# A change to a kernel

A Trainium2 kernel in raw Bass. Each change is traced through the code before it is run; then its result is given, and at the end why.

## The inputs

From the reference program:

~~~python
D_MODEL = 1024
BATCH = 1
SEQ = 512
DEPTH = 1
DEC_BATCH = 8
DEC_SEQ = 1
PAST_LEN = 4096
PAGE_SIZE = 128
A_GROUPS = 4
A_GROUP_W = 128
A_WIDTH = A_GROUPS * A_GROUP_W
CHUNK = 128
B_HEADS = 8
B_HEAD_DIM = 64
B_WIDTH = B_HEADS * B_HEAD_DIM
MOBA_BLOCK = 256
MOBA_TOPK = 3
Q_CHUNK = 8
MIX_WIDTH = A_WIDTH + B_WIDTH
IN_WIDTH = 3 * A_WIDTH + 4 * B_WIDTH
SPLIT_AT = (A_WIDTH, 2 * A_WIDTH, 3 * A_WIDTH, 3 * A_WIDTH + B_WIDTH,
            3 * A_WIDTH + 2 * B_WIDTH, 3 * A_WIDTH + 3 * B_WIDTH)
EPS = 1e-6
NEG = -1e30
kernel_name = "hymba_sgu_moba_alibi_step"
_drawn_inputs = setup_inputs
def setup_inputs(seed: int = 0) -> dict:
    key = jax.random.key(seed)
    ks = jax.random.split(key, 16)
    n_pages = PAST_LEN // PAGE_SIZE
    n_used = DEC_BATCH * n_pages
    n_phys = (n_used * 5 + 3) // 4
    perm = jax.random.permutation(ks[0], n_phys)
    page_table = perm[:n_used].reshape(DEC_BATCH, n_pages).astype(jnp.int32)
    nrm = jax.random.normal
    return {
        "x_prompt": nrm(ks[1], (BATCH, SEQ, D_MODEL), jnp.float32),
        "x_sample": nrm(ks[2], (DEC_BATCH, DEC_SEQ, D_MODEL), jnp.float32),
        "cache_k": nrm(ks[3], (DEPTH, n_phys, PAGE_SIZE, B_HEADS, B_HEAD_DIM), jnp.float32),
        "cache_v": nrm(ks[4], (DEPTH, n_phys, PAGE_SIZE, B_HEADS, B_HEAD_DIM), jnp.float32),
        "page_table": page_table,
        "g_pre": 1.0 + 0.05 * nrm(ks[5], (DEPTH, D_MODEL), jnp.float32),
        "w_in": nrm(ks[6], (DEPTH, D_MODEL, IN_WIDTH), jnp.float32) * D_MODEL ** -0.5,
        "sgu_gain": 1.0 + 0.05 * nrm(ks[7], (DEPTH, A_GROUPS, A_GROUP_W), jnp.float32),
        "sgu_w": nrm(ks[8], (DEPTH, A_GROUPS, CHUNK, CHUNK), jnp.float32) * CHUNK ** -0.5,
        "sgu_b": 1.0 + 0.1 * nrm(ks[9], (DEPTH, A_GROUPS, CHUNK), jnp.float32),
        "g_branch_a": 1.0 + 0.05 * nrm(ks[10], (DEPTH, A_WIDTH), jnp.float32),
        "g_branch_b": 1.0 + 0.05 * nrm(ks[11], (DEPTH, B_WIDTH), jnp.float32),
        "w_out": nrm(ks[12], (DEPTH, MIX_WIDTH, D_MODEL), jnp.float32) * MIX_WIDTH ** -0.5,
        "g_post": 1.0 + 0.05 * nrm(ks[13], (DEPTH, D_MODEL), jnp.float32),
    }
def setup_inputs(seed=0):
    import zlib
    import numpy as np
    out = dict(_drawn_inputs(seed))
    spreads = {}
    factors = {}
    for name, (base, spread) in spreads.items():
        noise = np.random.default_rng([zlib.crc32(name.encode()), seed]).standard_normal(out[name].shape)
        drawn = base * np.exp(spread * noise) if base else spread * noise
        out[name] = __import__('jax').numpy.asarray(drawn.astype(out[name].dtype))
    for name, factor in factors.items():
        out[name] = (out[name] * factor).astype(out[name].dtype)
    return out
~~~

## The kernel

This version passes the check below. Parts that the changes do not touch are left out, as marked.

~~~python
import concourse.bass as bass
import concourse.mybir as mybir
from contextlib import ExitStack
F32 = mybir.dt.float32
BF16 = mybir.dt.bfloat16
I32 = mybir.dt.int32
U32 = mybir.dt.uint32
ALU = mybir.AluOpType
ACT = mybir.ActivationFunctionType
AX = mybir.AxisListType
P = 128
D = 1024
KC = D // P
SEQ = 512
NT = SEQ // P
B = 8
H, HD = 8, 64
W = 512
G = 4
PAST = 4096
PAGE = 128
NPAGE = PAST // PAGE
BLK = 256
NB = PAST // BLK
TOP = 3
SQUARED = {"pj": ("va",), "spj": ("va", "ga")}
ROWS = PAGE // 2
EPS = 1e-6
SCALE = HD ** -0.5
NEG = -1e30
RING = 2048
SLOPES = [2.0 ** -(h + 1) for h in range(H)]
CHUNKS = ["k", "q", "v", "u", "va", "ga", "gb"]
COL = {"u": 0, "va": 1, "ga": 2, "q": 3, "k": 4, "v": 5, "gb": 6}
SUMS = 6
PARTS = 4
ROWSETS = NT + 4
ATT = [(2 * p + e, i) for p in range(H // 2) for i in range(NT) for e in range(2)]
def v_queue(b, k):
    if b < B - 1:
        return "POOL" if k == TOP - 1 else "SP"
    return ("SP", "POOL", "ACT")[k]
def make_plan():
    last = QUARTERS - 1
    lanes, spans, needs, rank = {}, {}, {}, {}
    def lane(eng, name, priority):
        lanes[eng, name] = []
        rank[eng, name] = priority
    def add(eng, name, s, lasts, *deps):
        lanes[eng, name].append(s)
        spans[eng, s] = lasts
        needs[eng, s] = deps
# ... lines 53 to 57 left out
    def project(s, lasts, *deps):
        add("PE", "project", s, lasts, *deps)
# ... lines 60 to 82 left out
    def total(x, squared):
        s = ("tot", x)
        add("PE", "sample" if x == "a" else "score", s, 0.2, ("ACT", squared))
        add("DVE", "sample" if x == "a" else "tail", s, 0.2, ("PE", s))
        add("POOL", "tiny", s, 1.0, ("DVE", s))
    def kt(t):
        add("PE", "side", ("kt", t), 0.5, ("ACT", ("pj", 0, t)))
        add("ACT", "side", ("kt", t), 0.6, ("PE", ("kt", t)))
    def sg(t):
        add("PE", "side", ("sg", t), 1.05, ("DVE", ("pj", 4, t)))
        add("DVE", "groups", ("sg", t), 1.3, ("PE", ("sg", t)))
        add("ACT", "squares", ("sq", 0, t), 0.8, ("DVE", ("sg", t)))
        if t == NT - 1:
            add("POOL", "root", ("root", 0), 1.2, ("ACT", ("sq", 0, t)))
# ... lines 97 to 106 left out
    for c in range(len(CHUNKS)):
        spj(c)
        name = CHUNKS[c]
        for t in range(NT):
            first = [("Q", ("w", c, WP - 1))] if c else [("DVE", ("xn", t))]
            for x in range(QUARTERS):
                s = ("pj", c, t) if x == last else ("pj0", c, t, x)
                landed = [("Q", ("w0", x))] if (c, t) == (0, 0) else []
                if t == NT - 1 and x == 0:
                    landed.append(("PE", ("spj", c)))
                project(s, TILE_US / QUARTERS, *(first if x == 0 else []), *landed)
            deps = [("PE", ("pj", c, t))]
            lasts = 0.6
            if name == "va":
                lasts = 2.6
                if t >= 2:
                    deps.append(("PE", ("sg", t - 2)))
            if name in ("ga", "gb"):
                lasts = 0.65
                if name == "ga" and t < 2:
                    deps.append(("PE", ("sg", NT - 2 + t)))
                if (name == "ga") == (t >= 2):
                    deps.append(("DVE", ("pj", 5, t - 2 if name == "ga" else t + 2)))
            if c == 0:
                deps.append(("POOL", ("xn", t)))
            if name == "q":
                add("DVE", "norm", ("pj", c, t), 0.7, *deps, ("ACT", ("rr",)))
# ... lines 134 to 169 left out
    def turn_y(t):
        for half in range(2):
            project(("yt", t, half), 0.5, ("DVE", ("pj", 6, t)))
            add("DVE", "out", ("yt", t, half), 0.7, ("PE", ("yt", t, half)))
    def out(t, half):
        for x in range(QUARTERS):
            s = ("op", t, half) if x == last else ("op0", t, half, x)
            project(s, TILE_US / QUARTERS, *([("DVE", ("yt", t, 1)), ("Q", ("w", 7 + half, WP - 1))] if x == 0 else []))
        add("ACT", "evacuate", ("op", t, half), 0.8, ("PE", ("op", t, half)))
        add("DVE", "out", ("op", t, half), 0.8, ("ACT", ("op", t, half)), ("ACT", ("res", 0)))
        if half == 1:
            add("POOL", "root", ("op", t, 1), 1.0, ("DVE", ("op", t, 1)))
            add("DVE", "scale", ("opf", t), 1.3, ("POOL", ("op", t, 1)), ("ACT", ("res", NT)))
            add("SP", "rows", ("yrow", t), 0.5, ("DVE", ("opf", t)))
# ... lines 184 to 191 left out
    for u in range(len(ATT) // 2 + 1):
# ... lines 193 to 202 left out
        if u >= 1:
# ... lines 204 to 207 left out
            if i == NT - 1:
                s = ("po", h)
                add("ACT", "turn", s, 0.7, ("PE", ("pv", h, i)))
                late.append(h)
        if u < len(ATT) // 2:
            for a in (2 * u, 2 * u + 1):
# ... lines 214 to 225 left out
    for b in range(B):
        for n in range(NB):
            deps = [("DVE", ("ex", b - 1, PARTS - 1))] if b else []
            if n >= FLIGHT:
                deps.append(("Q", ("k", b, n - FLIGHT)))
            add("POOL", "load", ("ld", b, n), 1.25, *deps)
            add("Q", "key", ("k", b, n), KEY_US, ("POOL", ("ld", b, n)))
            deps = [("Q", ("k", b, n))]
            if n < SUMS and b:
                deps.append(("DVE", ("sr", b - 1)))
            if n >= SUMS:
                deps.append(("PE", ("gs", b, (n - SUMS) // 4)))
            add("DVE", "gate", ("ks", b, n), 0.75, *deps)
        if b == 0:
# ... lines 240 to 260 left out
        for hh in range(2):
            free = [("PE", (f"pv{hh}", b - 1))] if b else []
            landed.append([])
            for k in range(TOP):
                eng = v_queue(b, k)
                more = [("POOL", ("ld", b + 1, NB - 1))] if eng == "POOL" and b < B - 1 else []
                add(eng, "fetch", ("fetch", b, hh, k), 7.0, ("DVE", ("pg", b)), *free, *more)
                add("Q", "value", ("v", b, hh, k), 1.8, (eng, ("fetch", b, hh, k)))
                landed[hh].append(("Q", ("v", b, hh, k)))
        for hh in range(2):
            s = (f"pv{hh}", b)
# ... lines 272 to 311 left out
    while True:
        best = None
        for x, line in lanes.items():
# ... lines 315 to 318 left out
            if eng == "PE" and bank(s):
                kind, size, _ = bank(s)
                if len(banks[kind]) >= size:
                    deps.append(banks[kind][-size])
                    if s[0] == "qq":
                        deps.append(banks[kind][1 - size])
            if any(d not in ends for d in deps):
                continue
# ... lines 327 to 351 left out
        if eng == "PE" and bank(s):
            banks[bank(s)[0]].append(bank(s)[2])
            if s[0] == "qq":
                banks["sb"].append(("DVE", ("qk", s[1] + 1, s[2])))
        clock[eng] = start + lasts
        ends[eng, s] = clock[eng] + {"Q": LANDS}.get(eng, 0.0)
        plan[eng].append(s)
        heads[x] += 1
    left = {x: line[heads[x]] for x, line in lanes.items() if heads[x] < len(line)}
    assert not left, left
    return plan
FLIGHT, WP, EARLY_SUMS, ROOT_HOLD, LANDS, LAST_MARGIN = 5, 4, 1.5, 3.0, 1.5, 0.3
PLAN_START = {"PE": 3.6, "ACT": 2.8, "DVE": 1.0, "POOL": 6.3, "SP": 18.0, "Q": 12.0}
LANDED = [(("x", 0), 4.3), (("x", 1), 10.5), (("x", 2), 12.5), (("x", 3), 14.5), (("xs",), 10.8), (("w", 1, WP - 1), 29.0),
          *[(("w0", x), 5.8 + 0.7 * x) for x in range(8)]]
TILE_US, KEY_US, LAG, MARGIN, SLACK, QUARTERS = 7.4, 1.65, 0.25, 0.6, 0.05, 8
DVE_LANES = "score norm scale out gate attention groups sample tail"
POOL_LANES = "root tiny load fetch"
def hymba_kernel(nc, x_prompt, x_sample, cache_k, cache_v, page_table, g_pre, w_in, sgu_gain, sgu_w,
                 sgu_b, g_branch_a, g_branch_b, w_out, g_post,
                 y_prompt, y_sample, k_prompt, v_prompt, k_sample, v_sample, sgu_v_sample):
    PLAN = make_plan()
    ORDER = PLAN
# ... lines 375 to 403 left out
    q_rows = nc.dram_tensor("q_rows", [B, W], F32, kind="Internal").ap()
    ctx = ExitStack()
    with ctx:
        def sb(name, shape, dt=F32):
            return ctx.enter_context(nc.sbuf_tensor(name, shape, dt))
        def pb(name):
            return ctx.enter_context(nc.psum_tensor(name, [P, 512], F32))
        def sem(name):
            return ctx.enter_context(nc.semaphore(name))
        K = sb("K", [P, NB, 2, W])
# ... lines 414 to 421 left out
        V = sb("V", [P, H * TOP, 2, HD])
# ... lines 423 to 482 left out
        MT = sb("MT", [H, B])
# ... lines 484 to 496 left out
        PA = [pb("PA0"), pb("PA1")]
        SB = [pb("SB0"), pb("SB1"), pb("SB2")]
        PO = pb("PO")
        DC = pb("DC")
        GB = pb("GB")
# ... lines 502 to 507 left out
        s_clear = sem("sample_rows_cleared")
        s_sums = sem("sum_over_quadrants_ready")
        s_pt = sem("page_table_loaded")
        s_ident = sem("identity_made")
        s_fold = sem("first_constants_made")
        s_const = sem("constants_made")
        s_k = [sem(f"k_block_loaded{n}") for n in range(NB)]
        s_v = [sem("v_rows_loaded0"), sem("v_rows_loaded1")]
        s_vp = [sem("v_rows_loaded_by_pool0"), sem("v_rows_loaded_by_pool1")]
        s_store = sem("stored")
        s_dve = sem("dve_done")
        s_act = sem("act_done")
        s_pool = sem("pool_done")
        s_ms = sem("mean_square_ready")
        s_mso = sem("mean_square_of_y_ready")
        s_across = sem("across_made")
        s_rs = sem("rstd_ready")
        pa_full = [sem("pa_full0"), sem("pa_full1")]
        pa_free = [sem("pa_free0"), sem("pa_free1")]
        sb_full = [sem("sb_full0"), sem("sb_full1"), sem("sb_full2")]
        sb_free = [sem("sb_free0"), sem("sb_free1"), sem("sb_free2")]
        dc_full, dc_free = sem("dc_full"), sem("dc_free")
        s_yT = sem("values_times_p_copied")
        s_ptused = sem("p_transposed_used")
        s_vns_stored = sem("vns_stored")
        s_sq = sem("out_squared")
        s_vn = sem("vn_ready")
        s_pmax = sem("prompt_max_ready")
        s_pexp = sem("prompt_exp_ready")
        s_ydone = sem("y_gated")
        s_vrow_stored = sem("v_rows_stored")
        s_krow_stored = sem("k_rows_stored")
        s_snr = sem("sn_ready")
        s_spr = sem("spread_ready")
        s_sel = sem("selection_ready")
        s_dsum = sem("k_rows_summed_by_dve")
        s_gs = sem("k_blocks_summed")
        s_gate = sem("block_sums_times_q")
        s_ext = sem("selected_k_times_q")
        s_scr = sem("selected_k_scored")
        s_mxr = sem("decode_max_ready")
        s_dgm = sem("max_diag_ready")
        s_pex = sem("decode_exp_ready")
        s_psm = sem("decode_sum_ready")
        s_obs = [sem("decode_rows_gathered0"), sem("decode_rows_gathered1")]
        s_tail = sem("tail_rows_loaded")
        s_ones = sem("ones_made")
        s_w0 = [sem(f"first_weights_loaded{x}") for x in range(QUARTERS)]
        s_diag = sem("rstd_diagonal_ready")
        s_qst = sem("q_rows_stored")
        s_qb = sem("q_row_spread")
        s_yas = sem("yas_ready")
        s_fin0 = sem("new_token_steps")
        s_sout = sem("sample_out_ready")
        s_vns = sem("vns_ready")
        s_xres = sem("x_residual_loaded")
        s_gpost = sem("g_post_loaded")
        s_xq = sem("sample_residual_loaded")
        s_yo = sem("y_tile_ready")
        s_fin = sem("fin_ready")
        s_pnT = sem("pnT_ready")
        block = ctx.enter_context(nc.Block())
        x_tile = [ya[:, 0:2, :], ya[:, 2:4, :], v[:, 0:2, :], v[:, 2:4, :]]
        def ones(rows, cols):
            return one[0:rows, :].broadcast_to([rows, cols])
        ptb = V[:, 0:2, :, :].rearrange("p a r d -> p (a r d)").bitcast(I32).rearrange("p (b n j) -> p b n j", b=B, j=2)
        xs_sb = ksum[:, 4:6, :].rearrange("p a b -> p (a b)")
        kq = ksum[:, :, :].rearrange("p s (x r d) -> p (s x) r d", x=4, r=2)
        sumq = ksum[:, 0, :]
        xres = [qT[:, 0:2, :], qT[:, 2:4, :], kT[:, 0:2, :], kT[:, 2:4, :]]
        stage = [pr[:, :, :], pT[:, :, :, :].rearrange("p a j q -> p a (j q)"), v[:, 2:4, :], vn[:, 0:2, :]]
        gpost = v[:, 0:2, :].rearrange("p a b -> p (a b)")
        diag = pr[:, 1, :]
        rrow = pT[:, 1, :, :].rearrange("p a q -> p (a q)")
        ws_rows = pr[:, 0, :].rearrange("p (g s) -> p g s", g=G)
        WCH = len(CHUNKS) + 2
        krow_t = [yb[:, t, :] for t in range(NT)]
        def w_src(c):
            if c < len(CHUNKS):
                o = COL[CHUNKS[c]] * W
                return w_in_v[:, :, o:o + W]
            return w_out_v[:, :, (c - len(CHUNKS)) * W:(c - len(CHUNKS) + 1) * W]
        def w_wait(eng, c):
            if c == 0:
                for x in range(QUARTERS):
                    eng.wait_ge(s_w0[x], 16)
            elif c % 2 == 0:
                eng.wait_ge(s_w[0], 16 * WP * (c // 2))
            else:
                eng.wait_ge(s_w[1], 16 * WP * (c // 2 + 1))
        def load_w(eng, c, x):
            kcs = slice(x * KC // WP, (x + 1) * KC // WP)
            eng.dma_start(wbuf[:, c % 2, kcs, :], w_src(c)[:, kcs, :]).then_inc(s_w[c % 2], 16)
        def pa_full_wait(eng, step):
            n = pa_use[step]
            eng.wait_ge(pa_full[n % 2], n // 2 + 1)
        def pa_evac_wait(eng, step):
            n = pa_use[step]
            eng.wait_ge(pa_free[n % 2], n // 2 + 1)
        def pa_begin(eng, step):
            n = pa_use[step]
            if n >= 2:
                eng.wait_ge(pa_free[n % 2], n // 2)
            return PA[n % 2]
        def sb_full_wait(eng, step):
            n = sb_use[step]
            eng.wait_ge(sb_full[n % 3], n // 3 + 1)
        def sb_evac_wait(eng, step):
            n = sb_use[step]
            eng.wait_ge(sb_free[n % 3], n // 3 + 1)
        def sb_begin(eng, step):
            n = sb_use[step]
            if n >= 3:
                eng.wait_ge(sb_free[n % 3], n // 3)
            return SB[n % 3]
        def sb_bank(step):
            return SB[sb_use[step] % 3]
        def sb_filled(ins, step):
            ins.then_inc(sb_full[sb_use[step] % 3], 1)
        def sb_emptied(ins, step):
            ins.then_inc(sb_free[sb_use[step] % 3], 1)
        ms_no, rs_no, mso_no = {}, {}, {}
        for s in ORDER["ACT"]:
            if s[0] in ("xn", "xs", "fin1", "sq") or (s[0] in ("pj", "spj") and CHUNKS[s[1]] in SQUARED[s[0]]):
                ms_no[s] = len(ms_no) + 1
        for s in ORDER["DVE"]:
            if s[0] == "op" and s[2] == 1:
                mso_no[s] = len(mso_no) + 1
        for s in ORDER["POOL"]:
            if s[0] in ("xn", "xs", "pj", "op", "tot", "spj", "root"):
                rs_no[s] = len(rs_no) + 1
        sq_use = {}
        for s in ORDER["ACT"]:
            if s[0] in ("op", "fop"):
                sq_use[s] = len(sq_use)
        dc_use = {}
        for s in ORDER["PE"]:
            if s[0] in ("sn", "bc", "mt", "mb", "pv0", "pv1", "fin0", "tot"):
                dc_use[s] = len(dc_use)
        def fetch_v(eng, b, hh, ranks, name):
            for k in ranks:
                for j in range(2):
                    regs = [eng.alloc_register(f"{name}{b}_{hh}_{k}_{j}_{i}") for i in range(H)]
                    row = TOP + 2 * k + j
                    eng.load(regs, selT[row:row + 1, b % 2, 0:H])
                    for h in range(hh, H, 2):
                        page = eng.snap(regs[h], min_val=0, max_val=n_phys - 1)
                        eng.dma_start(V[j * ROWS:(j + 1) * ROWS, h * TOP + k, :, :],
                                      v_pages[bass.ds(page, 1), :, :, h * HD:(h + 1) * HD]
                                      .rearrange("a p r d -> p (a r) d")).then_inc((s_vp if v_queue(b, k) == "POOL" else s_v)[hh], 16)
                    for r in regs:
                        eng.free_register(r)
        def sum_rows(eng, b, n):
            eng.wait_ge(s_k[n], 16 * (b + 1))
            if n < SUMS and b >= 1:
                eng.wait_ge(s_scr, b)
            if n in (4, 5) and b == 0:
                sb_full_wait(eng, ("xs",))
            if n >= SUMS:
                eng.wait_ge(s_gs, G * b + (n - SUMS) // 4 + 1)
            eng.tensor_tensor(ksum[:, n % SUMS, :], K[:, n, 0, :], K[:, n, 1, :], ALU.add).then_inc(s_dsum, 1)
        def wait_v(eng, b, hh):
            by_pool = sum(v_queue(x, k) == "POOL" for x in range(b + 1) for k in range(TOP))
            eng.wait_ge(s_v[hh], 16 * 4 * 2 * (TOP * (b + 1) - by_pool))
            if by_pool:
                eng.wait_ge(s_vp[hh], 16 * 4 * 2 * by_pool)
        def wait_v_free(eng, b, hh):
            if b >= 1:
                eng.wait_ge(dc_full, dc_use[(f"pv{hh}", b - 1)] + 1)
        @block.sync
        def _(sp):
            def load_x(t):
                sp.dma_start(x_tile[t], x_rows[t].rearrange("p (a b) -> p a b", a=2)).then_inc(s_xt[t], 16)
            load_x(0)
            for x in range(QUARTERS):
                kcs = slice(x * KC // QUARTERS, (x + 1) * KC // QUARTERS)
                sp.dma_start(wbuf[:, 0, kcs, :], w_src(0)[:, kcs, :]).then_inc(s_w0[x], 16)
            for t in range(1, NT):
                load_x(t)
            sp.dma_start(ws_rows, sgu_w.rearrange("l g t s -> t (l g) s")).then_inc(s_ws, 16)
            for x in range(WP):
                sp.wait_ge(s_k[x // 2], 16)
                load_w(sp, 1, x)
            for dst, src in ((gab[:, 0:4], g_branch_a.rearrange("l (k p) -> p (l k)", p=P)),
                             (gab[:, 4:8], g_branch_b.rearrange("l (k p) -> p (l k)", p=P)),
                             (sgub[:, :], sgu_b.rearrange("l g t -> t (l g)")),
                             (gain[:, :], sgu_gain.rearrange("l g c -> l (g c)").broadcast_to([P, W]))):
                sp.dma_start(dst, src, allow_slow_non_contiguous=True).then_inc(s_small, 16)
            for j in range(4):
                for dst, src in ((w00, sgu_w[:, j, 0, 0:1]), (b00, sgu_b[:, j, 0:1])):
                    sp.dma_start(dst[32 * j:32 * j + 32, :], src.broadcast_to([32, 1]),
                                 allow_slow_non_contiguous=True).then_inc(s_small, 16)
            sp.wait_ge(s_clear, 2)
            for j in range(4):
                sp.dma_start(gpostq[32 * j:32 * j + 32, :, :],
                             gpost_halves[:, :, j, :].broadcast_to([32, 2, P])).then_inc(s_xq, 16)
                sp.dma_start(xq[32 * j:32 * j + B, :, :], xs_halves[:, :, j, :]).then_inc(s_xq, 16)
            def store_rows(dst, src, done):
                for j in range(4):
                    sp.dma_start(dst[:, j * P:(j + 1) * P], src[32 * j:32 * j + B, :]).then_inc(done, 16)
            for s in PLAN["SP"]:
                kind = s[0]
                if kind == "krow":
                    t = s[1]
                    if t < NT:
                        pa_evac_wait(sp, ("pj", 0, t))
                        sp.dma_start(kp_rows[t], krow_t[t]).then_inc(s_krow_stored, 16)
                    else:
                        sb_evac_wait(sp, ("spj", 0))
                        store_rows(ks_rows, ks, s_krow_stored)
                elif kind == "vrow":
                    t = s[1]
                    if t < NT:
                        pa_evac_wait(sp, ("pj", 2, t))
                        sp.dma_start(vp_rows[t], v[:, t, :]).then_inc(s_vrow_stored, 16)
                    else:
                        sb_evac_wait(sp, ("spj", 2))
                        store_rows(vs_rows, vs, s_vrow_stored)
                elif kind == "vns":
                    sp.wait_ge(s_vns, 1)
                    store_rows(sv_rows, vns, s_vns_stored)
                elif kind == "qst":
                    sb_evac_wait(sp, ("spj", 1))
                    store_rows(q_rows, qs, s_qst)
                elif kind == "qb":
                    b = s[1]
                    if b == 0:
                        sp.wait_ge(s_qst, 16 * 4)
                    else:
                        sp.wait_ge(s_ext, b)
                    sp.dma_start(qb[:, :], q_rows[b:b + 1, :].broadcast_to([P, W])).then_inc(s_qb, 16)
                elif kind == "fetch":
                    b, hh, k = s[1:]
                    sp.wait_ge(s_sel, b + 1)
                    wait_v_free(sp, b, hh)
                    fetch_v(sp, b, hh, [k], "vs")
                elif kind == "obs":
                    b = s[1]
                    sp.wait_ge(dc_free, dc_use[("pv1", b)] + 1)
                    if b == 0:
                        sp.wait_ge(s_clear, 2)
                    for j in range(4):
                        sp.dma_start(obs[32 * j + b:32 * j + b + 1, :],
                                     osb[32 * j:32 * j + 1, b % 2, :]).then_inc(s_obs[b % 2], 16)
                elif kind == "tail":
                    sp.wait_ge(dc_free, dc_use[("pv1", B - 1)] + 1)
                    for j in range(4):
                        sp.dma_start(den[32 * j:32 * j + B, :], denr[:, :, 2 * j:2 * j + 2],
                                     allow_slow_non_contiguous=True).then_inc(s_tail, 16)
                elif kind == "yrow":
                    t = s[1]
                    for half in range(2):
                        sp.wait_ge(s_yo, 2 * t + half + 1)
                        sp.dma_start(y_rows[t][:, half * W:(half + 1) * W], xres[t][:, half, :]).then_inc(s_store, 16)
            sp.wait_ge(s_sout, 1)
            for j in range(2):
                sp.dma_start(ys_halves[:, :, j, :], xq[32 * j:32 * j + B, :, :]).then_inc(s_store, 16)
            sp.wait_ge(s_krow_stored, 16 * ROWSETS)
            sp.wait_ge(s_vns_stored, 16 * 4)
            sp.wait_ge(s_vrow_stored, 16 * ROWSETS)
            sp.wait_ge(s_store, 16 * (2 * NT + 4))
        @block.gpsimd
        def _(pool):
            n_pool = [0]
            def link(ins):
                n_pool[0] += 1
                ins.then_inc(s_pool, 1)
                pool.wait_ge(s_pool, n_pool[0])
            pool.dma_start(ptb.rearrange("p b n j -> p (b n j)"),
                           page_table.rearrange("(a b) n -> a (b n)", a=1).broadcast_to([P, B * NPAGE])).then_inc(s_pt, 16)
            link(pool.memset(ident[:, :], 0.0))
            pool.affine_select(out=ident[:, :], in_=ident[:, :], compare_op=ALU.not_equal, fill=1.0,
                               base=0, pattern=[[-1, P]], channel_multiplier=1).then_inc(s_ident, 1)
            link(pool.memset(hTs[:, :, :], 0.0))
            link(pool.memset(fold[:, :], 0.0))
            for j in range(3):
                link(pool.affine_select(out=fold[:, :], in_=fold[:, :], compare_op=ALU.not_equal, fill=1.0,
                                        base=-32 * j, pattern=[[-1, 32]], channel_multiplier=1))
            pool.affine_select(out=fold[:, :], in_=fold[:, :], compare_op=ALU.not_equal, fill=1.0,
                               base=-32 * 3, pattern=[[-1, 32]], channel_multiplier=1).then_inc(s_fold, 1)
            link(pool.memset(nhalf[:, :], -0.5))
            link(pool.iota(poff[:, :], [[0, 1]], base=0, channel_multiplier=1, allow_small_or_imprecise_dtypes=True))
            link(pool.tensor_scalar_add(poff[ROWS:P, :], poff[ROWS:P, :], -float(ROWS)))
            def make_kidx():
                pool.wait_ge(s_pt, 16)
                link(pool.tensor_copy(ptbf[:, :, :, :], ptb))
                for j in range(2):
                    p0 = j * ROWS
                    link(pool.tensor_scalar(kidx[p0:p0 + ROWS, :, :], ptbf[p0:p0 + ROWS, :, :, j], float(ROWS),
                                            poff[p0:p0 + ROWS, 0:1], ALU.mult, ALU.add))
                link(pool.memset(one[:, :], 1.0))
                link(pool.memset(win[:, :], 0.0))
                link(pool.memset(win[:, 31:32], 1.0))
                link(pool.memset(g128[:, :], 0.0))
                pool.memset(selw[:, :], 0).then_inc(s_ones, 1)
            def load_k(m):
                b, n = divmod(m, NB)
                pool.indirect_dma_start(K[:, n, :, :].rearrange("p r w -> p (r w)"), None, k_rows,
                                        bass.IndirectOffsetOnAxis(ap=kidx[:, b, n:n + 1], axis=0)
                                        ).then_inc(s_k[n], 16)
            def make_rstd(s, rows, col, n=1):
                if s[0] == "op":
                    pool.wait_ge(s_mso, mso_no[s])
                elif s[0] == "tot":
                    pool.wait_ge(dc_free, dc_use[s] + 1)
                else:
                    pool.wait_ge(s_ms, ms_no[("sq", s[1], NT - 1) if s[0] == "root" else s])
                at = slice(col, col + n)
                link(pool.tensor_scalar_add(rstd[0:rows, at], msum[0:rows, at], EPS))
                pool.tensor_tensor(rstd[0:rows, at], rstd[0:rows, at], nhalf[0:rows, 0:n], ALU.pow).then_inc(s_rs, 1)
            def make_constants():
                link(pool.iota(alibi[:, :], [[1, SEQ]], base=-(SEQ - P), channel_multiplier=-1,
                               allow_small_or_imprecise_dtypes=True))
                link(pool.affine_select(out=alibi[:, :], in_=alibi[:, :], compare_op=ALU.is_ge, fill=NEG,
                                        base=SEQ - P, pattern=[[-1, SEQ]], channel_multiplier=1))
                link(pool.iota(dist[:, :], [[1, 2]], base=-PAST, channel_multiplier=2,
                               allow_small_or_imprecise_dtypes=True))
                for h in range(H):
                    link(pool.tensor_scalar(calibi[:, h, :], dist[:, :], SLOPES[h], None, ALU.mult))
                    link(pool.memset(slope256[:, h:h + 1], SLOPES[h] * BLK))
                link(pool.iota(iota16[:, :], [[1, NB]], base=0, channel_multiplier=0,
                               allow_small_or_imprecise_dtypes=True))
                link(pool.memset(notown[:, :], 0.0))
                link(pool.affine_select(out=notown[:, :], in_=notown[:, :], compare_op=ALU.is_ge, fill=NEG,
                                        base=0, pattern=[[-2, 4]], channel_multiplier=1))
                link(pool.affine_select(out=notown[:, :], in_=notown[:, :], compare_op=ALU.is_ge, fill=NEG,
                                        base=1, pattern=[[2, 4]], channel_multiplier=-1))
                pool.wait_ge(s_ws, 16)
                for g in range(G):
                    link(pool.affine_select(out=ws_rows[:, g, :], in_=ws_rows[:, g, :], compare_op=ALU.is_ge,
                                            fill=0.0, base=0, pattern=[[-1, P]], channel_multiplier=1))
                pool.memset(osb[:, :, :], 0.0).then_inc(s_const, 1)
            for s in PLAN["POOL"]:
                kind = s[0]
                if kind == "xn":
                    make_rstd(s, P, s[1])
                elif kind == "xs":
                    pool.wait_ge(s_ms, ms_no[s])
                    link(pool.tensor_scalar_add(rstd[:, 4:5], msum[:, 4:5], EPS))
                    link(pool.tensor_tensor(rstd[:, 4:5], rstd[:, 4:5], nhalf[:, 0:1], ALU.pow))
                    pool.tensor_scalar(rstd[:, 5:6], rstd[:, 4:5], SCALE, None, ALU.mult).then_inc(s_rs, 1)
                elif kind == "const":
                    make_constants()
                elif kind == "fetch":
                    b, hh, k = s[1:]
                    pool.wait_ge(s_sel, b + 1)
                    wait_v_free(pool, b, hh)
                    fetch_v(pool, b, hh, [k], "vp")
                elif kind == "pj":
                    c, t = s[1], s[2]
                    make_rstd(s, P, 8 + 4 * t, 4)
                elif kind == "root":
                    make_rstd(s, P, 24 + 4 * s[1], 4)
                elif kind == "spj":
                    make_rstd(s, P, 32)
                elif kind == "tot":
                    make_rstd(s, P, {"a": 36, "b": 37, "y": 39}[s[1]])
                elif kind == "op":
                    make_rstd(s, P, 41 + 2 * s[1])
                elif kind == "ld":
                    b, n = s[1], s[2]
                    if (b, n) == (0, 0):
                        make_kidx()
                    if b >= 1 and n == 0:
                        pool.wait_ge(s_ext, b)
                    if n >= FLIGHT:
                        pool.wait_ge(s_k[n - FLIGHT], 16 * (b + 1))
                    load_k(NB * b + n)
        @block.tensor
        def _(pe):
            pe.wait_ge(s_ident, 1)
            def dc_begin(s):
                if dc_use[s] >= 1:
                    pe.wait_ge(dc_free, dc_use[s])
            def sample_rows(bank, w):
                for kc in range(KC):
                    for j in range(4):
                        last = pe.matmul(bank[32 * j:32 * j + 32, :], hTs[:, kc, :], w[:, kc, j * P:(j + 1) * P],
                                         start=(kc == 0), stop=(kc == KC - 1), tile_position=(0, 32 * j))
                return last
            for s in ORDER["PE"]:
                kind = s[0]
                if kind == "wt":
                    pe.wait_ge(s_const, 1)
                    bank = sb_begin(pe, s)
                    for g in range(G):
                        last = pe.transpose(bank[:, g * P:(g + 1) * P], ws_rows[:, g, :], ident[:, :])
                    sb_filled(last, s)
                elif kind == "xn":
                    t = s[1]
                    pe.wait_ge(s_xt[t], 16)
                    for half in range(2):
                        bank = sb_begin(pe, s + (half,))
                        for i in range(4):
                            last = pe.transpose(bank[:, i * P:(i + 1) * P],
                                                x_tile[t][:, half, i * P:(i + 1) * P], ident[:, :])
                        sb_filled(last, s + (half,))
                elif kind == "xs":
                    pe.wait_ge(s_xs, 16 * 4)
                    bank = sb_begin(pe, s)
                    for kc in range(KC):
                        last = pe.transpose(bank[:, kc * B:(kc + 1) * B],
                                            xs_sb[0:B, kc * P:(kc + 1) * P], ident[0:B, 0:B])
                    sb_filled(last, s)
                elif kind in ("pj0", "pj"):
                    c, t = s[1], s[2]
                    x = s[3] if kind == "pj0" else QUARTERS - 1
                    bank = PA[pa_use[("pj", c, t)] % 2]
                    if (c, t) == (0, 0):
                        pe.wait_ge(s_w0[x], 16)
                    if x == 0:
                        if t == 0 and c >= 1:
                            w_wait(pe, c)
                        if c == 0:
                            for half in range(2):
                                sb_evac_wait(pe, ("xn", t, half))
                        pa_begin(pe, ("pj", c, t))
                    for kc in range(x * KC // QUARTERS, (x + 1) * KC // QUARTERS):
                        if CHUNKS[c] == "q":
                            lhs, rhs = wbuf[:, c % 2, kc, t * P:(t + 1) * P], hT[:, kc, :]
                        else:
                            lhs, rhs = hT[:, kc, t * P:(t + 1) * P], wbuf[:, c % 2, kc, :]
                        last = pe.matmul(bank[:, :], lhs, rhs, start=(kc == 0), stop=(kc == KC - 1))
                    if kind == "pj":
                        last.then_inc(pa_full[pa_use[s] % 2], 1)
                elif kind == "spj":
                    c = s[1]
                    w_wait(pe, c)
                    if c == 0:
                        sb_evac_wait(pe, ("xs",))
                    bank = sb_begin(pe, s)
                    sb_filled(sample_rows(bank[:, 0:P], wbuf[:, c % 2, :, :]), s)
                elif kind == "tot":
                    dc_begin(s)
                    if s[1] == "y":
                        pe.wait_ge(s_sq, sq_use[("fop",)] + 1)
# ... lines 944 to 1106 left out
        def _(act):
# ... lines 1108 to 1113 left out
            def link(ins):
                n_act[0] += 1
                ins.then_inc(s_act, 1)
                act.wait_ge(s_act, n_act[0])
            squared = []
            wide_junk = pT[:, 0, :, :].rearrange("p a q -> p (a q)").bitcast(BF16)
            def mean_square(src, rows, col, width, n, done, at=0):
                if squared and at == 0:
                    act.wait_ge(*squared[-1])
                squared.append((done, n))
                out = wide_junk if src.shape[-1] > W else junk
                return act.activation(out[0:rows, at:at + src.shape[-1]], src, ACT.Square,
                                      scale=float(width) ** -0.5, accum_out=msum[0:rows, col:col + 1])
            n_ms, n_sq = [0], [0]
            def mean_squares(src, rows, col, width):
                n_ms[0] += 1
                mean_square(src, rows, col, width, n_ms[0], s_ms).then_inc(s_ms, 1)
            def group_squares(src, rows, col):
                n_ms[0] += 1
                for g in range(G):
                    last = mean_square(src[:, g * P:(g + 1) * P], rows, col + g, P, n_ms[0], s_ms, at=g * P)
                last.then_inc(s_ms, 1)
            def half_square(src, rows, col):
                n_sq[0] += 1
                mean_square(src, rows, col, D, n_sq[0], s_sq).then_inc(s_sq, 1)
# ... lines 1139 to 1278 left out
            def link(ins):
                n_dve[0] += 1
                ins.then_inc(s_dve, 1)
                dve.wait_ge(s_dve, n_dve[0])
            def rstd_wait(s):
                dve.wait_ge(s_rs, rs_no[s])
# ... lines 1285 to 1578 left out
_INS = ['x_prompt', 'x_sample', 'cache_k', 'cache_v', 'page_table', 'g_pre', 'w_in', 'sgu_gain', 'sgu_w',
        'sgu_b', 'g_branch_a', 'g_branch_b', 'w_out', 'g_post']
_OUTS = [(1, SEQ, D), (B, 1, D), (1, 1, SEQ, H, HD), (1, 1, SEQ, H, HD), (1, B, 1, H, HD), (1, B, 1, H, HD),
         (1, B, 1, W)]
def kernel(**inputs):
# ... lines 1584 to 1589 left out
    for name in _INS:
        a = _np.ascontiguousarray(inputs[name])
        arrays[f"in_{name}"] = a
        args.append(nc.dram_tensor(f"in_{name}", a.shape, _mybir.dt.from_np(a.dtype), kind="ExternalInput").ap())
    for i, shape in enumerate(_OUTS):
        args.append(nc.dram_tensor(f"out_{i}", shape, F32, kind="ExternalOutput").ap())
# ... lines 1596 to 1599 left out
~~~

## The check

Each version is built for the chip and then run in the instruction-level simulator with its race detector on. The run must end, and the outputs must be finite and agree with the reference within bounds. A version can fail by a data race, a semaphore race, a deadlock, NaN or inf, wrong values, a read of memory that it has not written, or a refusal by the build. The simulator fills memory that was never written with NaN and refuses most reads of bytes that still belong to an earlier tile.

## Change 1, to the kernel above

~~~diff
--- before.py
+++ after.py
@@ -705,6 +705,7 @@
             def store_rows(dst, src, done):
                 for j in range(4):
                     sp.dma_start(dst[:, j * P:(j + 1) * P], src[32 * j:32 * j + B, :]).then_inc(done, 16)
+            fetched = []
             for s in PLAN["SP"]:
                 kind = s[0]
                 if kind == "krow":
@@ -740,6 +741,9 @@
                     b, hh, k = s[1:]
                     sp.wait_ge(s_sel, b + 1)
                     wait_v_free(sp, b, hh)
+                    if fetched:
+                        sp.wait_ge(s_v[fetched[-1]], 16 * 4 * 2 * fetched.count(fetched[-1]))
+                    fetched.append(hh)
                     fetch_v(sp, b, hh, [k], "vs")
                 elif kind == "obs":
                     b = s[1]
~~~

### Trace

1. The diff, hunk by hunk.
- Hunk 1 adds `fetched = []` in the sync block after `store_rows`. It is a build-time Python list and emits no instruction.
- Hunk 2, in the `fetch` branch of the `PLAN["SP"]` loop, adds a wait on `s_v[fetched[-1]]` for `16 * 4 * 2 * fetched.count(fetched[-1])`, then `fetched.append(hh)`. It touches semaphores `s_v[0]` and `s_v[1]` only. No buffer, bank, shape or DMA changes.

2. Size of one fetch. `fetch_v(sp, b, hh, [k], "vs")` runs `for j in range(2)` and `for h in range(hh, H, 2)`, so 2 × 4 = 8 DMAs, each `.then_inc(..., 16)`. That is 128 per fetch, equal to `16 * 4 * 2`. The count uses the list before the append, so it covers every earlier SP fetch of that half, and the constant agrees.

3. First trips. For b < 7, `v_queue` gives SP the ranks k = 0 and 1 and POOL the rank k = 2. `make_plan` adds them to SP's `fetch` lane as (0,0,0), (0,0,1), (0,1,0), (0,1,1).
- (0,0,0): the list is empty, no wait.
- (0,0,1): `s_v[0] >= 128`.
- (0,1,0): `s_v[0] >= 256`.
- (0,1,1): `s_v[1] >= 128`.
POOL's rank goes to `s_vp`, since `fetch_v` tests `v_queue(b, k) == "POOL"`. At each of these waits all DMAs issued on the named semaphore sum to exactly the threshold, so only full completion meets it.

4. Middle trip, b = 3. Before it each half has 6 SP fetches.
- (3,0,0) waits `s_v[1] >= 768`, (3,0,1) waits `s_v[0] >= 896`.
- (3,1,0) waits `s_v[0] >= 1024`, (3,1,1) waits `s_v[1] >= 896`.
All are exact totals again.

5. Can SP hang here? Each threshold counts DMAs SP has already issued; their completion depends on no later SP instruction. Other increments could only raise the value, so no wait is unreachable. The suspicion of a deadlock closes on `fetched.append(hh)` standing after the wait.

6. Does SP alone feed `s_v`? For b = 7, `v_queue` returns `("SP", "POOL", "ACT")[k]`, so rank 2 is put on ACT by `add(eng, "fetch", ...)`. ACT's handler is left out, but `fetch_v` picks `s_vp` only for POOL and `s_v` otherwise. `wait_v` confirms this: for b = 7, `TOP * 8 - 8` = 16 fetches on `s_v[hh]`, being 15 from SP (2 × 7 + 1) and one from ACT. The passing code needs 16 × 128 = 2048 for the last row, the total of everything, which only all sixteen fetches can produce.

7. Last trips. (7,0,0): the previous entry is hh = 1 with 14 fetches, so the wait is `s_v[1] >= 1792`. ACT's fetch (7,1,2) also adds to `s_v[1]`, but its plan dependency `free` is PE's `pv1` of b = 6, whose V rows are that same 1792 worth (`wait_v` gives 128 × (21 − 7)). The PE wait itself is left out, so this trip is not counted as a fault.

8. (7,1,0): the previous entry is hh = 0 with 15 fetches, so the wait is `s_v[0] >= 1920`. The base after b = 6 is 1792. Fetch (7,0,0) on SP adds 128, and fetch (7,0,2) on ACT adds another 128 to the same semaphore. Both are planned after the same things: `("DVE", ("pg", 7))` and `pv0` of b = 6. Nothing printed puts ACT's fetch after SP's new wait, and nothing waits for it before.

9. Can the threshold be met by a mixture? Yes: ACT's eight DMAs landing first give 1920 with none of SP's landed, or 4 of each give 1920. The Trainium skill's DMA page warns of this: DMAs in flight sharing one semaphore let one DMA's early engine completions fill another's count, and completion is not FIFO. The wait can therefore be met by different increments.

10. Does data suffer? The wait only paces the next fetch; that fetch writes V slots with odd h, while (7,0,0) writes even h. PE's `wait_v` still asks for 2048. So no overlapping access or wrong value follows from the early release; the fault is in the semaphore itself.

11. Weighing. The hang and the count check close; the earlier waits are exact. The wait at (7,1,0), 1920 against a possible 2048 from two queues, is unordered with ACT's increments. The forecast is that the race detector reports a semaphore race on `s_v[0]` in the last decode row.

Verdict before the run: it fails with a semaphore race (chance of passing: 10 in 100).

### Result

The version failed with a semaphore race.

~~~text
SemaphoreRace: SP (I-2348) waits for semaphore $132 v_rows_loaded0 >= 1920, which can be met by Activation (I-6675) (incremented it to 1808), Activation (I-6684) (incremented it to 1824), Activation (I-6693) (incremented it to 1840), Activation (I-6702) (incremented it to 1856), SP (I-2282) (incremented it to 1872), Activation (I-6710) (incremented it to 1888), SP (I-2291) (incremented it to 1904), Activation (I-6719) (incremented it to 1920) and also by SP (I-2300) (incremented it to 1936), Activation (I-6728) (incremented it to 1952), SP (I-2309) (incremented it to 1968), Activation (I-6737) (incremented it to 1984), SP (I-2317) (incremented it to 2000), SP (I-2326) (incremented it to 2016), SP (I-2335) (incremented it to 2032), SP (I-2344) (incremented it to 2048): on hardware the wait may pass after either.
~~~

## Trying a fix

Steps 8 and 9 found it: SP's wait on `v_rows_loaded0 >= 1920` counts 15 SP fetches, while ACT's fetch (7,0,2) raises the same `s_v[0]` to 2048. A repair must give ACT's increments their own semaphores, and `wait_v` must count each queue separately.

~~~diff
--- before.py
+++ after.py
@@ -515,4 +515,6 @@
         s_v = [sem("v_rows_loaded0"), sem("v_rows_loaded1")]
         s_vp = [sem("v_rows_loaded_by_pool0"), sem("v_rows_loaded_by_pool1")]
+        s_va = [sem("v_rows_loaded_by_act0"), sem("v_rows_loaded_by_act1")]
+        v_done = {"SP": s_v, "POOL": s_vp, "ACT": s_va}
         s_store = sem("stored")
         s_dve = sem("dve_done")
@@ -655,5 +657,5 @@
                         eng.dma_start(V[j * ROWS:(j + 1) * ROWS, h * TOP + k, :, :],
                                       v_pages[bass.ds(page, 1), :, :, h * HD:(h + 1) * HD]
-                                      .rearrange("a p r d -> p (a r) d")).then_inc((s_vp if v_queue(b, k) == "POOL" else s_v)[hh], 16)
+                                      .rearrange("a p r d -> p (a r) d")).then_inc(v_done[v_queue(b, k)][hh], 16)
                     for r in regs:
                         eng.free_register(r)
@@ -668,8 +670,8 @@
             eng.tensor_tensor(ksum[:, n % SUMS, :], K[:, n, 0, :], K[:, n, 1, :], ALU.add).then_inc(s_dsum, 1)
         def wait_v(eng, b, hh):
-            by_pool = sum(v_queue(x, k) == "POOL" for x in range(b + 1) for k in range(TOP))
-            eng.wait_ge(s_v[hh], 16 * 4 * 2 * (TOP * (b + 1) - by_pool))
-            if by_pool:
-                eng.wait_ge(s_vp[hh], 16 * 4 * 2 * by_pool)
+            for queue, done in v_done.items():
+                fetches = sum(v_queue(x, k) == queue for x in range(b + 1) for k in range(TOP))
+                if fetches:
+                    eng.wait_ge(done[hh], 16 * 4 * 2 * fetches)
         def wait_v_free(eng, b, hh):
             if b >= 1:
~~~

Only SP now raises `s_v`, so each new wait equals the total SP has issued there, 1920 included. For b = 7 `wait_v` asks for 1920 on `s_v`, 1024 on `s_vp` and 128 on `s_va`, which together cover all 24 fetches of a half. Two more semaphores should fit. The risk is a left-out line of ACT that names `s_v` itself; the evenly spaced instruction numbers suggest that ACT calls `fetch_v`. Chance of passing: 92 in 100.

The patched version passed the check.

The run confirms the cure: each queue now has its own semaphore pair, SP's pacing stays in every row, and no order beyond the change's is added. The price is two semaphores. The forecast guessed that the left-out ACT handler calls `fetch_v`; the pass bears this out, since otherwise `wait_v` would wait for an `s_va` count that nothing raises. The patched version was not run on a chip. The words "A repair must" were too strong: separate semaphores are one repair, and ordering ACT's increments after SP's new wait would also satisfy the rule, though that was not tried.

## Why change 1 failed

The rule that decides the case comes from the checker's message: a wait must not be satisfiable by different increments that nothing orders. Before the change SP did not wait on `s_v` at all, and `wait_v` asked for the full total of the row, which no subset of the increments could reach.

On a chip the wait can indeed pass early, but it guards no data: (7,1,0) writes odd heads, (7,0,0) even ones, and `wait_v` asks for 2048 in full. The code suggests only the checker objects; not run on a chip.

The trace in hindsight. The forecast was right, by the true cause. Steps 8 and 9 decided it, and both hold. The message confirms the base, the mixture and the total.

Step 7 rested on left-out PE lines for the order of ACT's (7,1,2) after 1792. The result does not settle it: the message names only the 1920 wait, and in the patched version ACT no longer raises `s_v[1]`. Steps 6 and 8 rested on ACT's unseen handler. The message's Activation increments confirm them, and the passing run fits a handler that goes through `fetch_v`.

To carry over. When a wait is added on a DMA semaphore with a count kept by one issuing engine, check every row or case for a second engine that increments the same semaphore. An increment that the wait does not count is safe if it is ordered after the wait or after the increments that the wait counts; if it is ordered after neither, it can meet the threshold in place of a counted one.
